# A change to a kernel

A Trainium2 kernel in Tile. Each change is traced through the code before it is run; then its result is given, and at the end why.

## The inputs

From the reference program:

~~~python
D_MODEL = 1024
BATCH = 1
SEQ = 1024
DEPTH = 2
D_MIX = D_MODEL
A_HEADS = 4
A_HEAD_DIM = 64
A_WIDTH = A_HEADS * A_HEAD_DIM
CHUNK = 128
B_HEADS = 8
B_HEAD_DIM = 64
B_WIDTH = B_HEADS * B_HEAD_DIM
DILATED_PAIRS = ((128, 1), (512, 4), (2048, 16))
ROT_DIM = B_HEAD_DIM // 4
ROPE_THETA = 500000.0
C_WIDTH = D_MIX - A_WIDTH - B_WIDTH
SSM_GROUP = 16
SSM_GROUPS = C_WIDTH // SSM_GROUP
SSM_STATE = 64
DT_MIN = 0.001
DT_MAX = 0.1
PROJ_WIDTH = 2 * A_WIDTH + 3 * B_WIDTH + C_WIDTH
N_EXPERTS = 16
N_EXPERT_GROUPS = 4
EXPERTS_PER_GROUP = N_EXPERTS // N_EXPERT_GROUPS
TOP_K = 2
D_EXPERT = D_MODEL // 2
MOE_BLOCK = 128
ALPHA = (2.0 * DEPTH) ** 0.25
BETA = (8.0 * DEPTH) ** -0.25
LN_EPS = 1e-5
NEG_INF = -1e30
kernel_name = 'hybrid_gmlp_dilated_s5_moe_deepnorm'
~~~

The reference program's inputs, by name, type and shape:

~~~text
x: float32 [1, 1024, 1024]
c: float32 [1, 1024]
positions: int32 [1, 1024]
ada_w: float32 [2, 1024, 6144]
ada_b: float32 [2, 6144]
w_in: float32 [2, 1024, 2304]
gm_ln_g: float32 [2, 256]
gm_ln_b: float32 [2, 256]
gm_ws: float32 [2, 4, 128, 128]
gm_bs: float32 [2, 4, 128]
ssm_lam_re: float32 [2, 16, 64]
ssm_lam_im: float32 [2, 16, 64]
ssm_log_dt: float32 [2, 16]
ssm_b_re: float32 [2, 16, 64, 16]
ssm_b_im: float32 [2, 16, 64, 16]
ssm_c_re: float32 [2, 16, 16, 64]
ssm_c_im: float32 [2, 16, 16, 64]
ssm_d: float32 [2, 16, 16]
glu_w: float32 [2, 256, 256]
glu_b: float32 [2, 256]
w_out: float32 [2, 1024, 1024]
ln1_g: float32 [2, 1024]
ln1_b: float32 [2, 1024]
router_w: float32 [1024, 16]
router_bias: float32 [16]
exp_w_gate: float32 [2, 16, 1024, 512]
exp_w_up: float32 [2, 16, 1024, 512]
exp_w_down: float32 [2, 16, 512, 1024]
ln2_g: float32 [2, 1024]
ln2_b: float32 [2, 1024]
~~~

## The kernel

This version passes the check below. Parts that the changes do not touch are left out, as marked.

~~~python
import math
from contextlib import ExitStack
import concourse.bass as bass
import concourse.tile as tile
from concourse import mybir
F32 = mybir.dt.float32
F32R = mybir.dt.float32r
I32 = mybir.dt.int32
AF = mybir.ActivationFunctionType
OP = mybir.AluOpType
AX = mybir.AxisListType
PSUM = bass.MemoryType.PSUM
DRAM = bass.MemoryType.DRAM
ET = mybir.EngineType
T, D, DEPTH = 1024, 1024, 2
NT = T // 128
GRP, CH, ST = 16, 16, 64
NE, FE = 16, 512
# ... lines 19 to 56 left out
class Event:
    def __init__(self, at=None):
        self.at = at
# ... lines 60 to 70 left out
        f, fl, kind = getattr(self._e, name), self._fl, self._kind
# ... lines 72 to 75 left out
class Flow:
    def __init__(self):
        self.now, self.seq, self.idle = 0.0, 0, 0.0
        self.tasks, self.live, self.back, self.key = [], {}, {}, {}
        self.busy = {"act": 0.0, "dve": 0.0, "pool": 0.0, "sp": 0.0, "dma": 0.0}
        self.ready, self.last, self.loose, self.filled = {}, {}, set(), {}
        self.most, self.has, self.of = {}, {}, {}
# ... lines 83 to 114 left out
    def note(self, kind, op, a, k):
# ... lines 116 to 121 left out
        ins = [x for x in aps if not any(x is o for o in outs)]
# ... lines 123 to 126 left out
        self.busy[kind] = t
        self._done(kind, ins, outs, t)
        return t
    def dma(self, q, out, in_, ins=()):
        n = out.tensor.name
        outs = [] if self.last.get(n, 0.0) and self.last[n] == self.ready.get(n, (0.0, ""))[0] == self.filled.get(n) else [out]
        t = max(self.busy[q], self._start(q, [in_, *ins], outs))
        self.busy[q] = t = t + {"sp": 0.06, "act": 0.06, "pool": 1.05}[q]
        size = min(x.shape[0] * _free(x) for x in (out, in_))
        self.busy["dma"] = t = max(self.busy["dma"], t + 0.6) + size * 4 / 345e3
        self._done("dma", [in_, *ins], [out], t + 1.6)
        self.filled[n] = self.last[out.tensor.name]
        return t + 1.8
    def pe(self, us, out, ins, first=True):
# ... lines 141 to 144 left out
    def on(self, *xs):
        return ("until", max(self.ready[x.tensor.name][0] + 0.2 for x in xs))
    def spawn(self, gen, prio=0):
        t = {"g": gen, "p": prio, "n": self.seq, "at": 0.0, "need": None, "send": None, "done": Event()}
        self.seq += 1
        self.tasks.append(t)
        self.tasks.sort(key=lambda t: (t["p"], t["n"]))
        return t["done"]
    def free(self, *tiles):
        for t in tiles:
            n = t.tensor.name
            k = self.key.pop(n)
            g = self.of.pop(n, None)
            if g:
                self.has[g] -= 1
            self.live[k] -= 1
            self.back.setdefault(k, []).append(self.last.get(n, 0.0))
    def _slots(self, t):
        out = []
        for pl in t["need"][1]:
# ... lines 165 to 168 left out
            out += [(x, i, pl) for i, x in enumerate(sorted(b))]
# ... lines 170 to 181 left out
    def _grant(self, t):
        _, _, shape, dt, m = t["need"]
        got = []
        for at, i, pl in self._slots(t)[:m or 1]:
            pool, tag, bufs = pl[:3]
# ... lines 187 to 190 left out
            tl = pool.tile(shape, dt, name=tag, tag=tag, bufs=bufs)
# ... lines 192 to 200 left out
    def run(self, until):
        while any(e.at is None for e in until):
# ... lines 203 to 211 left out
            else:
                assert soon is not None, ["no task can go on"] + [
# ... lines 214 to 219 left out
    def _step(self, t):
# ... lines 221 to 234 left out
        elif r[0] != "go":
            t["need"] = r
RAWS, UNITS, CHUNK = 2, 6, 1024
class Unit:
    def __init__(self, src, pools, n=512, after=None):
        self.src, self.pools, self.n, self.after = src, pools, n, after
        self.loaded, self.ready, self.hold, self.scale = Event(), Event(), None, None
# ... lines 242 to 247 left out
class Trunk:
    def __init__(self, ctx, tc, I, out):
        self.tc, self.nc, self.I, self.out = tc, tc.nc, I, out
        fl = self.fl = Flow()
        self.free = fl.free
        self.v, self.a, self.g = (Eng(fl, e, k) for e, k in (
            (tc.nc.vector, "dve"), (tc.nc.scalar, "act"), (tc.nc.gpsimd, "pool")))
        self.cp = ctx.enter_context(tc.tile_pool(name="consts", bufs=1))
        self.wp = ctx.enter_context(tc.tile_pool(name="w", bufs=1))
        self.ps = ctx.enter_context(tc.tile_pool(name="ps", bufs=1, space=PSUM))
        self.dp = ctx.enter_context(tc.tile_pool(name="dram", bufs=1, space=DRAM))
        self.queue = []
    def pool(self, stack, name, side=None):
        kw = {"side": side} if side else {}
        return stack.enter_context(self.tc.tile_pool(name=name, bufs=1, **kw))
    def bank(self, kinds="B", m=None):
        n = {"A": 3, "B": 2, "Y": 2, "C": 1}
        return ("tile", [(self.ps, "bank" + k, n[k]) for k in kinds], [128, 512], F32, m)
    def tile(self, pool, shape, dt, tag, bufs, m=None):
        return ("tile", [(pool, tag, bufs)], shape, dt, m)
    def dma(self, out, in_, q="sp"):
        {"sp": self.nc.sync, "act": self.nc.scalar, "pool": self.nc.gpsimd}[q].dma_start(out, in_)
        return self.fl.dma(q, out, in_)
# ... lines 271 to 283 left out
        return self.dma(dst, bass.AP(tensor=row.tensor, offset=row.offset,
                                     ap=[[0, dst.shape[0]], [1, dst.shape[-1]]]), q)
    def pace(self, us):
        while self.fl.busy["dve"] > self.fl.now + us:
            yield ("until", self.fl.busy["dve"] - us)
    def calm(self):
        return self.pace(self.slack)
    def split(self, hi, lo, src):
        self.a.activation(hi, src, AF.Copy)
        return self.v.tensor_sub(lo, src, hi.bitcast(F32)) + 0.2
    def rstd(self, tp, var, n=1):
        v = self.v
        mk = lambda s, dt=F32, b=2: tp.tile([128, n], dt, name="rs_" + s, tag=f"rs_{s}{n}", bufs=b)
        a, g, t, y = mk("a"), mk("g", I32), mk("t"), mk("y", F32, 3)
        c2, k = 0.703952253, 2.38924456
        b, e = -1.25 / 0.375 / c2 ** 2, 1.875 / 0.375 / c2 ** 4
        f = 0.375 * c2 ** 5
        v.tensor_scalar(a, var, f ** -2, EPS * f ** -2, op0=OP.mult, op1=OP.add)
        v.tensor_scalar(g, a.bitcast(I32), -0.5, 1595932665.0 - 2.0 ** 31, op0=OP.mult, op1=OP.add)
        z = g.bitcast(F32)
        if n == 1:
            v.tensor_scalar(t, a, z, z, op0=OP.mult, op1=OP.mult)
        else:
            v.tensor_mul(t, a, z)
            v.tensor_mul(t, t, z)
        v.scalar_tensor_tensor(y, t, -k, z, op0=OP.add, op1=OP.mult)
        if n == 1:
            v.tensor_scalar(t, a, y, y, op0=OP.mult, op1=OP.mult)
        else:
            v.tensor_mul(t, a, y)
            v.tensor_mul(t, t, y)
        v.scalar_tensor_tensor(t, t, b, t, op0=OP.add, op1=OP.mult)
        v.scalar_tensor_tensor(y, t, e, y, op0=OP.add, op1=OP.mult)
        return y
    def stats(self, tp, xs, width, junk=None):
        n, nb = len(xs), max(1, width // 512)
        mv = tp.tile([128, n, 2], F32, name="bn_m", tag=f"bn_m{n}", bufs=3)
        for j, x in enumerate(xs):
            if junk is not None and (j or n == 1):
                s = tp.tile([128, 2], F32, name="bn_a", tag="bn_a", bufs=2)
                self.a.activation(junk, x, AF.Copy, accum_out=s[:, 0:1])
                self.a.activation(s[:, 1:2], s[:, 0:1], AF.Copy, scale=-1.0 / (32 * D))
                self.a.activation(mv[:, j, 0:1], s[:, 0:1], AF.Copy, scale=1.0 / D)
                self.a.activation(junk, x, AF.Square, bias=s[:, 1:2], scale=1.0 / 32, accum_out=mv[:, j, 1:2])
                continue
            st = tp.tile([128, nb, 6], F32, name="bn_s", tag="bn_s", bufs=3)
            for k in range(nb):
                self.v.bn_stats(st[:, k], x[:, k * (width // nb):(k + 1) * (width // nb)])
            self.v.bn_aggr(mv[:, j], st.rearrange("p a b -> p (a b)"))
        rs = self.rstd(tp, mv[:, :, 1], n)
        return [(mv[:, j, 0:1], rs[:, j:j + 1]) for j in range(n)]
    def affine(self, dst, x, st, scale, shift, tmp):
        self.v.scalar_tensor_tensor(tmp, x, st[0], scale, op0=OP.subtract, op1=OP.mult)
        self.v.scalar_tensor_tensor(dst, tmp, st[1], shift, op0=OP.mult, op1=OP.add)
    def mm(self, out, l, r, start, stop, us=None, **kw):
        self.nc.tensor.matmul(out, l, r, start=start, stop=stop, **kw)
        n = _free(r)
        if us is None:
            us = n * (1 if l.dtype == F32R and n >= 256 else 4) / 2400
        self.fl.pe(us + 0.003, out, [l, r], start)
    def mm3(self, out, xh, xl, wh, wl, start, stop):
        self.mm(out, xh, wh, start, False)
        self.mm(out, xh, wl, False, False)
        self.mm(out, xl, wh, False, stop)
    def tr(self, out, x, perm=None):
        k = x.shape[0]
        self.nc.tensor.transpose(out, x, self.ident[:k, :k] if perm is None else perm)
        self.fl.pe(0.11, out, [x])
    def tr4(self, pb, xs, perm=None):
        for k, x in enumerate(xs):
# ... lines 354 to 357 left out
    def consts(self):
        nc, cp, v = self.nc, self.cp, self.v
        cc = cp.tile([128, 8], F32, name="cc")
        self.dma(cc, self.I["c"].rearrange("o (p k) -> p (o k)", k=8))
        self.slack = 0.5
        self.csel = cp.tile([128, 8, 32], F32, name="csel")
        v.memset(self.csel, 0.0)
        J = cp.tile([128, 128], I32, name="J")
        self.g.iota(J, pattern=[[1, 128]], base=0, channel_multiplier=-1)
        self.ident = cp.tile([128, 128], F32, name="ident")
        v.tensor_scalar(self.ident, J, 0.0, None, op0=OP.is_equal)
        self.upper = cp.tile([128, 128], F32, name="upper")
        v.tensor_scalar(self.upper, J, 0.0, None, op0=OP.is_ge)
        self.ones = cp.tile([128, 128], F32, name="ones")
        v.memset(self.ones, 1.0)
        self.mask = self.loose(cp.tile([128, 448], F32, name="mask"))
        self.perm = self.loose(cp.tile([128, 2, 128], F32, name="perm"))
        self.rope = self.loose(cp.tile([128, 2, NT, 8], F32, name="rope"))
# ... lines 376 to 380 left out
    def masks(self, tp):
        v = self.v
        mk = lambda s, dt=F32: tp.tile([128, 9], dt, name="mk_" + s)
        Di, b, Df, m, t, M = mk("i", I32), mk("b", I32), mk("f"), mk("m"), mk("t"), mk("M")
# ... lines 385 to 400 left out
    def spread_masks(self, tp):
        R = tp.tile([128, T], F32, name="mk_R")
        self.dma(R, bass.AP(tensor=self.dist.tensor, offset=self.dist.offset, ap=[[1, 128], [1, T]]), "act")
        J = tp.tile([128, 128], I32, name="mk_J")
# ... lines 405 to 410 left out
        pb = yield self.bank()
        self.mm(pb[:, 0:192], X[0], R[:, 0:768:4], True, True)
        self.mm(pb[:, 192:448], X[1], R[:, 768:1024], True, True)
        self.a.activation(self.mask, pb[:, 0:448], AF.Copy)
# ... lines 415 to 417 left out
        mk = lambda s: tp.tile([128, n], F32, name="sc_" + s)
# ... lines 419 to 462 left out
        mk = lambda s: tp.tile([128, n], F32, name=f"ex_{s}{tag}")
# ... lines 464 to 492 left out
    def param_loads(self, tp):
        I = self.I
# ... lines 495 to 505 left out
    def ssm_params(self, tp, R, L0, pos):
        cp, v = self.cp, self.v
# ... lines 508 to 510 left out
        pb = yield self.bank()
# ... lines 512 to 517 left out
        mk = lambda s: tp.tile([128, 16], F32, name=s)
# ... lines 519 to 541 left out
        for n, k0 in ((16, 0), (8, 4)):
            E = self.loose(cp.tile([128, 2, n, 16], F32, name=f"turn{n}"))
# ... lines 544 to 552 left out
        ap = self.ap = cp.tile([128, 2, 9, 16], F32, name="ap")
# ... lines 554 to 561 left out
        apr = self.apr = cp.tile([128, 2, 8, 16], F32, name="apr")
# ... lines 563 to 565 left out
        f = self.f = cp.tile([128, 2, 16], F32, name="fz")
# ... lines 567 to 581 left out
        r8 = self.r8 = cp.tile([128, 16], F32, name="r8")
# ... lines 583 to 588 left out
    def ssm_loads(self, l, tp):
        I = self.I
        tl = lambda s, sh: tp.tile(sh, F32, name="s_" + s, tag="s_" + s, bufs=1)
        B, Cn, Ds = tl("B", [128, 2, 8, 16]), tl("Cn", [128, 2, 2, 64]), tl("Ds", [16, 16, 16])
        for c, (bn, cn) in enumerate((("ssm_b_re", "ssm_c_re"), ("ssm_b_im", "ssm_c_im"))):
            for h in range(2):
                gs = slice(h * 8, h * 8 + 8)
# ... lines 596 to 599 left out
    def ssm_setup(self, l, tp, B, Cn, Ds):
        v = self.v
        tl = lambda s, sh: tp.tile(sh, F32, name="s_" + s, tag="s_" + s, bufs=1)
        yield ("until", self.fl.on(B, Cn, Ds)[1] + 40.0 * l)
        pb = yield self.bank()
# ... lines 605 to 607 left out
        self.a.activation(C.rearrange("p a b c -> p (a b c)"), pb[:, 0:256], AF.Copy)
# ... lines 609 to 615 left out
        v.tensor_mul(Ds, Ds, self.ident[0:16, 0:16][:, None, :].to_broadcast([16, 16, 16]))
# ... lines 617 to 619 left out
    def ssm_quarter(self, l, q, tp, Bb, C, Ds):
        v, S = self.g if l == 0 and q % 2 else self.v, self.ssm[l][q]
        tl = lambda s, sh: self.tile(tp, sh, F32, "s_" + s, 2 - l if s in ("W", "t9") else 1)
        g2 = slice(q * 2, q * 2 + 2)
        G = slice(l * 8 + q * 2, l * 8 + q * 2 + 2)
# ... lines 625 to 641 left out
        at = [self.dma(S[:, 3].rearrange("p (c k n) -> p c k n", c=2, k=2),
                       CA[:, :, :, 1:9].rearrange("p a b c d -> p a b (c d)"))]
        pk2 = yield self.bank("BY", 2)
        for k in range(2):
            for c in range(2):
                for h in range(2):
                    self.mm(pk2[h][0:16, k * 128:k * 128 + 128], Bb[h * 64:h * 64 + 64, c, q * 2 + k],
# ... lines 649 to 651 left out
        for h in range(2):
            self.a.activation(K[:, h * 2:h * 2 + 2].rearrange("p a b -> p (a b)"), pk2[h][0:16, 0:256], AF.Copy)
# ... lines 654 to 668 left out
        pb = yield self.bank()
        self.tr4(pb, [W[:, c, k].rearrange("p a b -> p (a b)") for c in range(2) for k in range(2)])
        self.a.activation(V.rearrange("p a b c -> p (a b c)"), pb, AF.Copy)
# ... lines 672 to 674 left out
        sh = [128, 2, 8, 16]
        ub = [self.turn[1][:, c, :, G].rearrange("p k g -> p g k")[:, :, :, None].to_broadcast(sh) for c in range(2)]
        lb = [self.turn[0][:, c, :, G].rearrange("p k g -> p g k")[:, :, None, :].to_broadcast(sh) for c in range(2)]
# ... lines 678 to 680 left out
        at.append(self.dma(S[:, 0], V.rearrange("p a b c -> p (a b c)")))
        at.append(self.dma(S[:, 1], E.rearrange("p a b c -> p (a b c)")))
        self.ssm_ready[l][q].at = max(at)
        self.free(E, V)
    def ada_first(self):
        I, n = self.I, 1024
        wsrc = I["ada_w"][0].rearrange("(p k) n -> k p n", k=8)
        ws, at = [], {}
        for k in range(8):
# ... lines 690 to 718 stand in the diff
                yield ("until", at[h, k])
                for c in range(2):
                    for q in range(4):
                        self.mm(pb[c][32 * q:32 * q + 32, 0:128], self.csel[:, k],
                                ws[k][:, h, c * 512 + q * 128:c * 512 + q * 128 + 128], k == 0, k == 7, 0.14,
                                tile_position=(0, 32 * q))
                if not h:
                    self.free(ws[k])
                yield ("go",)
            yield self.fl.on(ab)
            for c in range(2):
                o, b = c * 128, (h * 2 + c) * 128
# ... lines 731 to 739 stand in the diff
        yield ("wait", before)
        I, cp = self.I, self.cp
        ws = {}
        def load():
            for l, n in chunks:
                src = I["ada_w"][l].rearrange("(p k) n -> k p n", k=8)
                for k in range(8):
                    w = yield self.tile(cp, [128, 512], F32, "ada_w", 3)
                    self.dma(w, src[k][:, n * 512:n * 512 + 512])
                    ws[l, n, k] = w
        self.fl.spawn(load(), 4)
        for l, n in chunks:
            ab = yield from self.ada_bias(l, n)
            pb = None
            for k in range(8):
# ... lines 755 to 758 left out
                if pb is None:
                    pb = yield self.bank("C")
                self.ada_mm(pb, k, w)
                self.free(w)
            yield from self.ada_end(l, n, ab, pb)
    def ada_bias(self, l, n):
        ab = yield self.tile(self.cp, [128, 128], F32, "ada_b", 1)
        self.g.memset(ab, 0.0)
        self.dma(ab[0:128:32], self.I["ada_b"][l, n * 512:n * 512 + 512].rearrange("(q n) -> q n", q=4))
        return ab
    def ada_mm(self, pb, k, w):
        for q in range(4):
            self.mm(pb[32 * q:32 * q + 32, 0:128], self.csel[:, k], w[:, q * 128:q * 128 + 128],
                    k == 0, k == 7, 0.07, tile_position=(0, 32 * q))
    def ada_end(self, l, n, ab, pb):
        m = yield self.tile(self.cp, [128, 128], F32, "ada_m", 1)
        one = 1.0 if (n // 2) in (1, 2, 4, 5) else 0.0
        self.v.scalar_tensor_tensor(m, pb[:, 0:128], one, ab, op0=OP.add, op1=OP.add)
        self.free(pb, ab)
        yield self.fl.on(m)
        t = self.dma(self.modrow[l, n * 512:n * 512 + 512].rearrange("(q n) -> q n", q=4), m[0:128:32])
        self.free(m)
        self.ada_ready[l][n].at = t
    def mod(self, tp, l, i, tag):
        t = tp.tile([128, D], F32, name="mod", tag=tag, bufs=1)
        ev = Event()
        def g():
            for n in (2 * i, 2 * i + 1):
                yield ("wait", self.ada_ready[l][n])
# ... lines 788 to 793 stand in the diff
            ev.at = self.bcast_load(t, src)
            yield ("go",)
        self.fl.spawn(g(), -1.5)
        return t, ev
    def loader(self, units, before):
        if before:
            yield ("wait", before[0])
        for u in units:
            if u.after:
                yield ("wait", u.after)
            if isinstance(u, Whole):
                u.tile = yield ("tile", u.pools, [128, 2 * CHUNK], F32, None)
                self.dma(u.tile.rearrange("p (k n) -> p k n", n=u.n), u.src())
# ... lines 807 to 811 left out
            self.dma(u.raw.rearrange("p (k n) -> p k n", n=u.n), u.src())
            u.loaded.at = self.fl.on(u.raw)[1]
    def splitter(self, units, before):
        if before:
            yield ("wait", before[1])
        for u in units:
# ... lines 818 to 822 left out
            if u.scale:
                g, last = u.scale
                yield ("wait", g.ready)
                r = u.raw.rearrange("p (k n) -> p k n", n=u.n)
                self.v.tensor_mul(r, r, g.tile[:, None, :].to_broadcast([128, CHUNK // u.n, u.n]))
                if last:
                    self.free(g.tile)
            if u.tile is None:
                u.tile = yield ("tile", u.pools, [128, 2, CHUNK], F32R, None)
            u.ready.at = self.split(u.tile[:, 0], u.tile[:, 1], u.raw)
            self.free(u.raw)
            yield ("go",)
# ... lines 835 to 883 stand in the diff
        return [Unit(lambda u=u: src[u][:, :, c0:c0 + n], [(self.wp, "wu", UNITS)], n) for u in range(8 // kc)]
    def project(self, sets, last=False):
        for i in range(NT):
            yield ("wait", self.hT_ready[i])
            x = self.hT[i]
            for units, n, after in sets:
                kc = CHUNK // n
                pb = yield self.bank("A")
                for j, u in enumerate(units):
                    yield ("wait", u.ready)
                    for k in range(kc):
                        kk = j * kc + k
                        self.mm3(pb[:, :n], x[:, 0, kk], x[:, 1, kk], u.part(0, k), u.part(1, k), kk == 0, kk == 7)
                    if i == NT - 1:
                        self.free(u.tile)
                    if j % 2:
                        yield ("go",)
# ... lines 901 to 903 left out
    def gmlp_setup(self, l, tp):
        I, v = self.I, self.v
        g = self.gm = {}
        mk = lambda s, sh: tp.tile(sh, F32, name="gm_" + s, tag="gm_" + s)
# ... lines 908 to 915 left out
        pb = yield self.bank()
# ... lines 917 to 920 left out
        self.pa_open.at = self.fl.now
    def gmlp(self, l, i, pb):
        yield ("wait", self.pa_open)
        v, g, tp = self.v, self.gm, self.pa
# ... lines 925 to 930 left out
        self.affine(vv, vv, self.stats(tp, [vv], 256)[0], g["lg"], g["lb"], t)
        yield self.fl.on(uv)
        p2 = yield self.bank()
        for h in range(4):
            self.mm(p2[:, h * 64:h * 64 + 64], g["wt"][:, h], vv[:, h * 64:h * 64 + 64], True, True, 0.12)
# ... lines 936 to 940 left out
        p3 = yield self.bank()
        for k in range(2):
            self.tr(p3[:, k * 128:k * 128 + 128], t[:, k * 128:k * 128 + 128])
        at = yield self.tile(tp, [128, 2, 256], F32R, "at", 2)
        self.split(at[:, 0], at[:, 1], p3[:, 0:256])
# ... lines 946 to 955 left out
    def s_after(self, l, i, pb, tp):
        t = yield self.tile(tp, [128, 256], F32, "st", 2)
        self.a.activation(t, pb[:, 0:256], AF.Copy)
# ... lines 959 to 962 left out
    def s_turn(self, l, U, tp):
# ... lines 964 to 969 left out
        for q in range(4):
            o = slice(q * 4, q * 4 + 4)
            src = S0[:, :, q * 64:q * 64 + 64].rearrange("p s (g c) -> p g s c", g=4)
            if q % 2:
                self.v.tensor_copy(U0[:, o], src)
            else:
                self.a.activation(U0[:, o], src, AF.Copy)
        for q in range(4):
            yield ("until", self.fl.on(U0)[1] if q == 0 else 0.0)
            pb = yield self.bank()
# ... lines 980 to 982 left out
    def v_after(self, l, i, pb, vt):
        t = self.a.activation(vt[:, i], pb, AF.Copy)
# ... lines 985 to 993 left out
    def rotate(self, i, pb, scale, tp, dst=None):
        v = self.v
        q = yield self.tile(tp, [128, 512], F32, "q", 2)
        self.a.activation(q, pb, AF.Copy, scale=scale)
# ... lines 998 to 1002 left out
        r = tp.tile([128, 4, 8, 8], F32, name="r", tag="r", bufs=1)
# ... lines 1004 to 1012 left out
        p2 = yield self.bank()
        self.tr4(p2, [q[:, k * 128:k * 128 + 128] for k in range(4)], self.perm[:, 0])
        self.free(q)
        t = self.a.activation(dst, p2.rearrange("p (k t) -> p k t", k=4), AF.Copy)
# ... lines 1017 to 1026 left out
    def s5_quarter(self, l, q, U, Y, sp, ends):
        v = self.v
        fl = lambda a: a.rearrange("p a b -> p (a b)")
        mk = lambda n, sh: self.tile(sp, sh, F32, n, 2)
# ... lines 1031 to 1038 left out
        pb = yield self.bank("YA")
# ... lines 1040 to 1072 left out
        pb = yield self.bank("YA", 2)
# ... lines 1074 to 1089 left out
        I, v = self.I, self.v
        tp = self.pool(stack, "s5", "right")
# ... lines 1092 to 1133 left out
        self.c_ready.at = t
# ... lines 1135 to 1142 left out
        pb = yield self.bank("AY", 2)
# ... lines 1144 to 1164 left out
        at = [c * 128 for c in range((far + 3) // 4)]
# ... lines 1166 to 1232 left out
    def route_consts(self, tp):
        nc, cp, v = self.nc, self.cp, self.v
        mk = lambda s, sh, dt=F32: cp.tile(sh, dt, name="rc_" + s)
        c = self.rc = {}
        it = tp.tile([128, 256], I32, name="rc_it")
        def iota(s, sh, pattern, base=0, mult=0):
# ... lines 1239 to 1284 left out
    def w_out(self, l):
        src = self.I["w_out"][l].rearrange("(h k p) (m n) -> m h p k n", h=4, k=2, m=2)
# ... lines 1287 to 1290 left out
        def load():
            for m, g in enumerate(gates):
                g.tile = yield self.tile(self.cp, [128, 512], F32, "ada_w", 3)
                yield ("wait", self.ada_ready[l][4 + m])
# ... lines 1295 to 1318 left out
    def mix_main(self, l, i, units, m, x, last):
        pb = []
        m4 = m.rearrange("p a (k t) -> p a k t", k=8)
        for hf in range(2):
            b = yield self.bank("A")
            pb.append(b)
            for kh in range(4):
                u = units[hf * 4 + kh]
                yield ("wait", u.ready)
                for k in range(2):
                    kk = kh * 2 + k
# ... lines 1330 to 1339 left out
    def mix_tail(self, l, i, pb, x, last):
        v = self.v
        yield ("wait", self.mp_open)
        tp, bc = self.mp, self.mbc
# ... lines 1344 to 1347 left out
        for hf in range(2):
# ... lines 1349 to 1351 left out
        yield ("wait", bc["lg"][1])
        yield ("wait", bc["lb"][1])
# ... lines 1354 to 1357 left out
        if last:
            st = self.stats(tp, [x], D)
            self.a.activation(xa, x, AF.Copy, scale=ALPHA)
        else:
            st = self.stats(tp, [x], D, xa)
            self.a.activation(xa, x, AF.Copy, scale=ALPHA)
            yield self.fl.on(st[0][1])
        yield ("wait", bc["sc"][1])
        yield ("wait", bc["sh"][1])
# ... lines 1367 to 1398 left out
    def choose(self, j, tp):
        v, c, r = self.v, self.rc, self.rt
        mk = lambda s, *n: tp.tile([128, *n], F32, name="ch_" + s, tag="ch_" + s, bufs=1)
        sc, e12 = r["sc"][:, j:j + 4], r["e"][:, j:j + 4]
        if j == 0:
            v.memset(r["cnt"], 0.0)
        sel, ri, rg = mk("sel", 4, NE), mk("ri", 16, 4), mk("rg", 4, 4)
# ... lines 1406 to 1410 left out
        v.scalar_tensor_tensor(top, ri, 2.0, s4(sel), op0=OP.is_lt, op1=OP.mult)
# ... lines 1412 to 1447 left out
        mk = lambda s, *n: tp.tile([128, *n], F32, name="ce_" + s, tag="ce_" + s, bufs=1)
# ... lines 1449 to 1454 left out
        self.early_on.at = self.fl.on(r["eo"])[1]
# ... lines 1456 to 1458 left out
        mk = lambda s, *n, b=1: tp.tile([128, *n], F32, name="ce_" + s, tag="ce_" + s, bufs=b)
# ... lines 1460 to 1470 left out
        n, at = j + 4, j // 4 * EARLY
# ... lines 1472 to 1480 left out
        pb = yield self.bank()
# ... lines 1482 to 1497 left out
    def place(self, tp, xp):
        v, c, r = self.v, self.rc, self.rt
        mk = lambda s, sh, dt=F32: tp.tile(sh, dt, name="pl_" + s, tag="pl_" + s)
# ... lines 1501 to 1504 left out
        pos, some = mk("pos", [128, 1, n]), mk("some", [128, n])
# ... lines 1506 to 1535 left out
        bc = lambda t: t[:, None, :].to_broadcast([128, NT, NE])
# ... lines 1537 to 1556 left out
        self.ord_ready.at = self.fl.on(r["ord"])[1]
        pb = yield self.bank("YC")
# ... lines 1559 to 1574 left out
        at = mk("at", [128, NBLK])
        v.tensor_copy(at, pb[:, :NBLK])
        self.to_row(r["idx"], at, tp, "pl_t")
        self.idx_ready.at = self.fl.on(r["idx"])[1]
# ... lines 1579 to 1581 left out
        self.wsl_ready.at = self.fl.on(r["wsl"])[1]
        self.free(pb)
        ic, b3, of = mk("ic", [128, NE]), tmp([128, NOVER, NE]), mk("of", [128, NOVER])
# ... lines 1585 to 1609 left out
    def whole_src(self, l, w, h, e):
        src = self.I[("exp_w_gate", "exp_w_up", "exp_w_down")[w]][l]
        src = src.rearrange("e (p h k) n -> e h p (k n)", h=2, k=2 if w == 2 else 4)
# ... lines 1613 to 1630 left out
        ev.tile = yield ("tile", self.xslots, [128, n, 8, 128], dt, None)
# ... lines 1632 to 1642 left out
        for b, ev in enumerate(evs):
# ... lines 1644 to 1658 left out
        ev.at = self.fl.on(ev.tile)[1]
# ... lines 1660 to 1672 left out
    def expert(self, l, lanes, blocks, xes, ends, tp, early=False, keep=False):
# ... lines 1674 to 1676 left out
        for ln in lanes:
# ... lines 1678 to 1719 left out
    def down(self, l, lanes, b, hid, up, tp, work):
# ... lines 1721 to 1743 left out
        for h in range(nu):
# ... lines 1745 to 1747 left out
            for k in range(kc):
                for n in range(2):
                    kk = h * kc + k
# ... lines 1751 to 1787 left out
    def over(self, l, n):
        nc, v, tc, I, r = self.nc, self.nc.vector, self.tc, self.I, self.rt
        with ExitStack() as stk:
            tp = self.pool(stk, "over", "right")
            mk = lambda s, sh, dt=F32, b=1: tp.tile(sh, dt, name="ov_" + s, tag="ov_" + s, bufs=b)
            with tc.For_i(0, n, 1) as i:
# ... lines 1794 to 1806 left out
                bank = lambda: self.ps.tile([128, 512], F32, name="bankB", tag="bankB", bufs=2)
# ... lines 1808 to 1816 left out
                for w, nm in enumerate(("exp_w_gate", "exp_w_up")):
                    o = bank()
                    src = I[nm][l].rearrange("e (p h k) n -> e h p (k n)", h=2, k=4)
                    for hf in range(2):
                        wt = mk("w", [128, 4, 512], F32, 3)
                        nc.sync.dma_start(wt, src[bass.ds(e, 1), hf].rearrange("e p (k n) -> p (e k) n", k=4))
                        for k in range(4):
                            kk = hf * 4 + k
                            nc.tensor.matmul(o, xT[:, kk], wt[:, k], start=kk == 0, stop=kk == 7)
# ... lines 1826 to 1828 left out
                pb = bank()
# ... lines 1830 to 1832 left out
                nc.scalar.activation(hT.rearrange("p a b -> p (a b)"), pb, AF.Copy)
                ys = [bank(), bank()]
                src = I["exp_w_down"][l].rearrange("e (p h k) n -> e h p (k n)", h=2, k=2)
                for hf in range(2):
                    wt = mk("w", [128, 4, 512], F32, 3)
                    nc.sync.dma_start(wt, src[bass.ds(e, 1), hf].rearrange("e p (k n) -> p (e k) n", k=4))
                    for k in range(2):
                        for nn in range(2):
                            kk = hf * 2 + k
                            nc.tensor.matmul(ys[nn], hT[:, kk], wt[:, k * 2 + nn], start=kk == 0, stop=kk == 3)
                y = mk("y", [128, D])
                for nn in range(2):
                    s = slice(nn * 512, nn * 512 + 512)
# ... lines 1846 to 1848 left out
    def leave(self, l, tp):
        v, a, g, I = self.v, self.a, self.g, self.I
        mk = lambda s, sh: tp.tile(sh, F32, name="lv_" + s)
        xs = [mk(f"x{i}", [128, D]) for i in range(NT)]
        lg, lb, junk = mk("lg", [128, D]), mk("lb", [128, D]), mk("junk", [128, D])
        load = lambda i: self.dma(xs[i], self.xa[l][i * 128:i * 128 + 128])
# ... lines 1855 to 1858 left out
        for i in range(4, NT):
            load(i)
        mv, rs, nm = {}, {}, {}
        def begin(*tiles):
            for i in tiles:
                m = mv[i] = mk(f"mv{i}", [128, 2])
                if i % 2:
                    t = mk(f"s{i}", [128, 2])
                    a.activation(junk, xs[i], AF.Copy, accum_out=t[:, 0:1])
                    a.activation(t[:, 1:2], t[:, 0:1], AF.Copy, scale=-1.0 / (32 * D))
                    a.activation(m[:, 0:1], t[:, 0:1], AF.Copy, scale=1.0 / D)
                    a.activation(junk, xs[i], AF.Square, bias=t[:, 1:2], scale=1.0 / 32, accum_out=m[:, 1:2])
                else:
                    t = mk(f"s{i}", [128, 2, 6])
                    for k in range(2):
                        v.bn_stats(t[:, k], xs[i][:, k * 512:k * 512 + 512])
                    v.bn_aggr(m, t.rearrange("p a b -> p (a b)"))
        def scales(*tiles):
            n = len(tiles)
            var, neg = mk(f"var{tiles[0]}", [128, n]), mk(f"neg{tiles[0]}", [128, n])
            for j, i in enumerate(tiles):
                v.tensor_copy(var[:, j:j + 1], mv[i][:, 1:2])
            r = self.rstd(tp, var, n)
            for j, i in enumerate(tiles):
                rs[i], nm[i] = r[:, j:j + 1], neg[:, j:j + 1]
                v.scalar_tensor_tensor(nm[i], mv[i][:, 0:1], -1.0, rs[i], op0=OP.mult, op1=OP.mult)
        def normed(*tiles):
            for i in tiles:
                a.activation(xs[i], xs[i], AF.Identity, bias=nm[i], scale=rs[i])
        def end(i, e):
            x = xs[i]
            if e is None:
                self.affine(x, x, (mv[i][:, 0:1], rs[i]), lg, lb, x)
# ... lines 1892 to 1911 left out
    def prep(self, st, tp, loads, sets):
        yield from self.masks(tp)
        yield from self.ssm_params(tp, *loads)
        st.close()
        with ExitStack() as st:
            yield from self.spread_masks(self.pool(st, "mk", "right"))
        with ExitStack() as st:
            rp = self.pool(st, "rc", "right")
# ... lines 1920 to 1927 left out
        with ExitStack() as st:
            yield from self.ssm_setup(0, self.pool(st, "setup", "right"), *sets)
        with ExitStack() as st:
            z = self.pool(st, "zero", "right").tile([128, D], F32, name="zero")
# ... lines 1932 to 1936 left out
    def emit(self):
        fl, dp = self.fl, self.dp
        self.modrow = dp.tile([DEPTH, 6 * D], F32, name="modrow")
        two = lambda n, sh: [dp.tile(sh, F32, name=f"{n}{l}") for l in range(DEPTH)]
# ... lines 1941 to 1946 left out
        self.ssm_ready = [[Event() for q in range(4)] for l in range(DEPTH)]
        self.ada_ready = [[Event() for n in range(12)] for l in range(DEPTH)]
        self.wpools, self.raws = [(self.wp, "wu", UNITS)], [(self.wp, "raw", RAWS)]
        fl.most = {"w": 5, "x": 4, "m": 1, "e": 2}
# ... lines 1951 to 1954 left out
            self.layer(l)
    def first_units(self, l):
        return [self.w_in(l, 1536), self.w_in(l, 2048, 256), self.w_in(l, 0)]
    def front(self, l):
        I = self.I
        self.lv, self.ln_s = ExitStack(), ExitStack()
        self.vt = self.loose(self.pool(self.lv, "vt", "left").tile([128, NT, 512], F32, name="vt"))
        ln = self.ln = self.pool(self.ln_s, "ln", "left")
# ... lines 1963 to 1971 stand in the diff
        self.a_ready, self.b_ready, self.q_ready, self.k_ready = ev(), ev(), ev(), ev()
        self.hT_ready, self.s_ready, self.mix_done, self.chosen = ev(), ev(), ev(), ev(2)
        self.c_ready, self.b_left, self.left, self.late_left = Event(), [4] * NT, [4, 4], 2 * NT
        self.pa_open, self.kq_open, self.at_open, self.s5_go = ev(4)
        self.vc, self.vc_ready = [None] * 2, ev(2)
        self.hT, self.q = [None] * NT, [None] * NT
        ra, lu, lk, pa_s, kq_s, at_s = (ExitStack() for _ in range(6))
        self.slots = [(self.pool(ra, "hT", "right"), "hT", NT)]
        self.wslots, self.xslots, self.mslots, self.eslots = ([(*self.slots[0], g)] for g in "wxme")
        ln, bc = self.ln, self.bc
        if l == 0:
            st, sb = ExitStack(), ExitStack()
            sets = self.ssm_loads(0, self.pool(sb, "ssm_in", "right"))
            tp = self.pool(st, "prm", "right")
            loads = self.param_loads(tp)
        ins = [fl.spawn(self.enter(l, t, ln, bc), t[0]-2) for t in ((0,), (1,), (2, 3), (4, 5), (6, 7))]
        uv, us, ua = self.w_first
        uk, uq = self.w_in(l, 1024), self.w_in(l, 512)
        if l == 0:
            fl.spawn(self.ada_first(), -1)
            for u in uq:
                u.hold = self.s5_go
            self.weights([u for us in self.w_first for u in us] + uk + uq)
            fl.spawn(self.ada([(0, n) for n in range(4, 12)], self.hT_ready[1]), 4)
            prep = fl.spawn(self.prep(st, tp, loads, sets), 4)
        else:
            fl.spawn(self.ada([(1, n) for n in range(6, 12)], Event(0.0)), 4)
# ... lines 1999 to 2003 left out
        def first():
            yield from self.project([(uv, 512, lambda i, pb: task(vs, self.v_after, l, i, pb, self.vt)),
                                     (us, 256, lambda i, pb: task(tails, self.s_after, l, i, pb, ln))])
# ... lines 2007 to 2017 left out
        mk = fl.spawn(keys(), 5)
# ... lines 2019 to 2027 left out
        fl.run(ins + [m1])
# ... lines 2029 to 2037 left out
        with ExitStack() as st:
            fl.run([fl.spawn(self.s_turn(l, U, self.pool(st, "S0", "right")), 1)])
# ... lines 2040 to 2043 left out
        self.at_open.at = fl.now
        uo = self.w_out(l)
        self.mp_open, self.late, self.mixed = ev(3)
# ... lines 2047 to 2051 left out
        def out():
            for i in range(NT):
                yield from self.mix(l, i, uo, i == NT - 1)
# ... lines 2055 to 2065 left out
        self.mp_open.at = fl.now
        bc = self.mbc = {k: (mp.tile([128, D], F32, name=k), Event()) for k in ("lg", "lb", "sc", "sh")}
        def rows():
            for k, r in (("lg", I["ln1_g"][l]), ("lb", I["ln1_b"][l])):
                bc[k][1].at = self.bcast_load(bc[k][0], r)
            for k, i in (("sc", 4), ("sh", 3)):
                for n in (2 * i, 2 * i + 1):
                    yield ("wait", self.ada_ready[l][n])
                bc[k][1].at = self.bcast_load(bc[k][0], self.modrow[l, i * D:(i + 1) * D])
        fl.spawn(rows(), 4)
        self.ord_ready, self.idx_ready, self.wsl_ready, self.early_on = ev(4)
        self.eidx_ready, self.ew_ready = ev(2), ev(2)
# ... lines 2078 to 2081 left out
        self.weights([u for ps in ORDER for us in zip(*(ue[p] for p in ps)) for u in us])
        fl.most["e"] = 2
        eu = self.early_units(l, [(self.wp, "wu", UNITS)] + self.eslots)
        ends, fx = [], [Event() for _ in range(2 * EARLY)]
        eg = fl.spawn(self.gather_first(l, 0, fx[:EARLY], [(mp, "mx", 5)], None), 3)
        fl.run(self.chosen[:1])
        self.eg2 = [None, Event()]
        def early_row():
            t = yield ("tile", self.eslots, [128, D], F32, None)
            for n in (10, 11):
                yield ("wait", self.ada_ready[l][n])
            self.eg2[0] = t
            self.eg2[1].at = self.bcast_load(t, self.modrow[l, 5 * D:6 * D])
# ... lines 2095 to 2108 left out
        with ExitStack() as st:
            tp = self.pool(st, "exp", "right")
# ... lines 2111 to 2113 left out
            self.g2 = self.mod(tp, l, 5, "g2")
# ... lines 2115 to 2118 left out
            for ps in ORDER:
                bs = range(BASE[ps[0]] // 128, -(-(BASE[ps[-1]] + CAPS[ps[-1]]) // 128))
                xes = [Event() for _ in bs]
                for b, xe in zip(bs, xes):
# ... lines 2123 to 2152 left out
def kernel(**inputs):
# ... lines 2154 to 2157 left out
    arrays, I = {}, {}
    for name in _INS:
        a = np.ascontiguousarray(inputs[name])
        arrays[f"in_{name}_dram"] = a
        I[name] = nc.dram_tensor(f"in_{name}_dram", a.shape, mybir.dt.from_np(a.dtype), kind="ExternalInput").ap()
# ... lines 2163 to 2169 left out
~~~

## The check

Each version is built for the chip and then run in the instruction-level simulator with its race detector on. The run must end, and the outputs must be finite and agree with the reference within bounds. A version can fail by a data race, a semaphore race, a deadlock, NaN or inf, wrong values, a read of memory that it has not written, or a refusal by the build. The simulator fills memory that was never written with NaN and refuses most reads of bytes that still belong to an earlier tile. Tile gives a tile its slot at its first write; tiles of one tag take their slots in the order in which the code first writes them, while other ready work may be reordered; a deadlock over slots is found when the kernel is built. The race detector takes semaphore waits and drains, with what follows from them, as order. Queue order serves between TensorE's matmuls and transposes, except in the row-tile case below; on another engine it does not order a compute instruction's write after an earlier compute instruction's read, whatever the distance. It also counts as data races, when nothing orders them, two engines on one PSUM bank and 32-partition quadrant, reads included; two matmuls from different row tiles of one tiling mode into one bank and quadrant; and two Pool instructions in which different Q7 cores both read or both write the same 16 partitions, the cores being counted from each operand's start partition. A wait on an engine's compute instruction covers its earlier compute instructions. Most reads of SBUF or PSUM bytes last written under another tensor's name are refused, padding included.

## Change 1, to the kernel above

~~~diff
--- before.py
+++ after.py
@@ -690,29 +690,19 @@
             ws.append(self.loose((yield ("tile", self.slots, [128, 2, n], F32, None))))
         ab, *m = yield self.tile(self.cp, [128, 512], F32, "ada_w", 3, 3)
         self.v.memset(ab, 0.0)
-        sel = yield self.tile(self.cp, [128, 128], F32, "ada_m", 1)
-        self.v.memset(sel, 0.0)
-        for q in range(4):
-            self.v.memset(sel[32 * q:32 * q + 1], 1.0)
         self.dma(ab[0:128:32].rearrange("q (n c) -> q n c", n=4),
                  I["ada_b"][0, 0:2 * n].rearrange("(n q c) -> q n c", n=4, q=4), "act")
         for h in (1, 0):
             for k in range(8):
                 at[h, k] = self.dma(ws[k][:, h], wsrc[k][:, h * n:h * n + n])
-        def spread(h):
+        def columns(h):
             t, ev = self.bc["sc" if h else "sh"]
             yield self.fl.on(m[h])
-            pb = yield self.bank("AYB", 4)
-            for q in range(4):
-                r = slice(32 * q, 32 * q + 32)
-                for c in range(2):
-                    self.mm(pb[q][:, c * 128:c * 128 + 128], sel[r], m[h][r, c * 128:c * 128 + 128], True, True, 0.3)
-                    yield ("go",)
-                o = t.rearrange("p (c q n) -> p q c n", c=2, q=4)[:, q]
-                src = pb[q][:, 0:256].rearrange("p (c n) -> p c n", c=2)
-                e = self.v.tensor_copy(o, src) if q % 2 else self.a.activation(o, src, AF.Copy)
-                ev.at = e + 0.2 if q == 3 else None
-            self.free(m[h], *pb)
+            pb = yield self.bank("AY")
+            for c in range(2):
+                self.mm(pb[:, c * 4:c * 4 + 4], m[h][:, c * 128:c * 128 + 128], self.ident[:, 0:128:32], True, True, 0.2)
+            ev.at = self.v.tensor_copy(t, pb[:, 0:8]) + 0.2
+            self.free(m[h], pb)
         for h in (1, 0):
             pb = yield self.bank("AY", 2)
             for k in range(8):
@@ -731,9 +721,9 @@
                 self.v.scalar_tensor_tensor(m[h][:, o:o + 128], pb[c][:, 0:128], float(h), ab[:, b:b + 128],
                                             op0=OP.add, op1=OP.add)
             self.free(*pb)
-            e = self.fl.spawn(spread(h), 0)
+            e = self.fl.spawn(columns(h), -2)
         yield ("wait", e)
-        self.free(ab, sel)
+        self.free(ab)
         yield ("wait", self.hT_ready[1])
         self.slack = 8.0
     def ada(self, chunks, before, late=3.0):
@@ -788,6 +778,12 @@
             ev.at = self.bcast_load(t, self.modrow[l, i * D:(i + 1) * D])
         self.fl.spawn(g(), 0)
         return t, ev
+    def mod_columns(self, l):
+        for i, k in enumerate(("sh", "sc")):
+            t, ev = self.bc[k]
+            for n in (2 * i, 2 * i + 1):
+                yield ("wait", self.ada_ready[l][n])
+            ev.at = self.dma(t, self.modrow[l, i * D:(i + 1) * D].rearrange("(k p) -> p k", p=128), "act")
     def row(self, tp, src, tag):
         t, ev = tp.tile([128, D], F32, name=tag, tag=tag, bufs=1), Event()
         def g():
@@ -835,49 +831,56 @@
     def weights(self, units):
         b = self.queue[-1] if self.queue else None
         self.queue.append((self.fl.spawn(self.loader(units, b), 0), self.fl.spawn(self.splitter(units, b), 1)))
-    def transpose_in(self, i, h):
+    def transpose_in(self, i, h, bc, tp):
+        v, a, b = self.v, self.a, self.fl.busy
         t = self.hT[i] = yield ("tile", self.slots, [128, 2, 8, 128], F32R, None)
         for q in range(2):
             pb = yield self.bank()
             self.tr4(pb, [h[:, (q * 4 + k) * 128:(q * 4 + k + 1) * 128] for k in range(4)])
+            for k in ("sc", "sh"):
+                yield ("wait", bc[k][1])
+            yield self.fl.on(pb)
+            f = yield self.tile(tp, [128, 512], F32, "hf", 2)
+            for k in range(4):
+                kk, o = q * 4 + k, slice(k * 128, k * 128 + 128)
+                sc, sh = bc["sc"][0][:, kk:kk + 1], bc["sh"][0][:, kk:kk + 1]
+                if b["dve"] + 0.5 < b["act"]:
+                    v.tensor_scalar(f[:, o], pb[:, o], sc, sh, op0=OP.mult, op1=OP.add)
+                else:
+                    a.activation(f[:, o], pb[:, o], AF.Identity, bias=sh, scale=sc)
+            self.free(pb)
             o = slice(q * 4, q * 4 + 4)
-            self.split(t[:, 0, o], t[:, 1, o], pb.rearrange("p (k n) -> p k n", k=4))
-            self.free(pb)
+            self.split(t[:, 0, o], t[:, 1, o], f.rearrange("p (k n) -> p k n", k=4))
+            self.free(f)
             yield ("go",)
         self.hT_ready[i].at = self.fl.on(t)[1]
     def enter(self, l, tiles, tp, bc):
         n = len(tiles)
-        xs = yield self.tile(tp, [128, D], F32, "x", 4, n)
+        xs = yield self.tile(tp, [128, D], F32, "x", 5, n)
         for i, x in zip(tiles, xs):
             self.dma(x, (self.I["x"][0] if l == 0 else self.xa[l - 1])[i * 128:i * 128 + 128])
         yield self.fl.on(*xs)
+        junk = tp.tile([128, D], F32, name="junk", tag="junk", bufs=1) if n > 1 else None
         if l:
-            hs = yield self.tile(tp, [128, D], F32, "t", 2, n)
-            junk = hs[-1]
-            st = self.stats(tp, xs, D, junk if n > 1 else None)
+            st = self.stats(tp, xs, D, junk)
             for k in ("lg", "lb"):
                 yield ("wait", bc[k][1])
             for k, x in enumerate(xs):
+                yield from self.pace(1.0)
                 self.affine(x, x, st[k], bc["lg"][0], bc["lb"][0], x)
                 yield ("go",)
             yield self.fl.on(*xs)
             for i, x in zip(tiles, xs):
                 self.dma(self.xres[i * 128:i * 128 + 128], x)
-        else:
-            hs, junk = xs, tp.tile([128, D], F32, name="junk", tag="junk", bufs=1)
-        st = self.stats(tp, xs, D, junk if n > 1 else None)
-        for k in ("sc", "sh"):
-            yield ("wait", bc[k][1])
+        st = self.stats(tp, xs, D, junk)
         for k, x in enumerate(xs):
             yield from self.pace(1.0)
-            self.affine(hs[k], x, st[k], bc["sc"][0], bc["sh"][0], hs[k])
+            self.v.tensor_scalar(x, x, st[k][0], st[k][1], op0=OP.subtract, op1=OP.mult)
             yield ("go",)
-        if l:
-            self.free(*xs)
-        for k, i in enumerate(tiles):
-            yield self.fl.on(hs[k])
-            yield from self.transpose_in(i, hs[k])
-            self.free(hs[k])
+        for i, x in zip(tiles, xs):
+            yield self.fl.on(x)
+            yield from self.transpose_in(i, x, bc, tp)
+            self.free(x)
     def w_in(self, l, c0, n=512):
         kc = CHUNK // n
         src = self.I["w_in"][l].rearrange("(h k p) n -> h p k n", k=kc, p=128)
@@ -1963,9 +1966,9 @@
         self.bc = bc = {}
         if l:
             bc["lg"], bc["lb"] = self.row(ln, I["ln2_g"][l - 1], "lg"), self.row(ln, I["ln2_b"][l - 1], "lb")
-            bc["sc"], bc["sh"] = self.mod(ln, l, 1, "sc"), self.mod(ln, l, 0, "sh")
-        else:
-            bc["sc"], bc["sh"] = ((ln.tile([128, D], F32, name=n), Event()) for n in ("sc", "sh"))
+        bc["sc"], bc["sh"] = ((ln.tile([128, 8], F32, name=n), Event()) for n in ("sc", "sh"))
+        if l:
+            self.fl.spawn(self.mod_columns(l), 0)
     def layer(self, l):
         fl, dp, I = self.fl, self.dp, self.I
         ev = lambda n=NT: [Event() for _ in range(n)]
~~~

### Trace

1. The hunks, in order.
 - `ada_first`: `sel` (tag `ada_m`) goes. `spread(h)` with four banks becomes `columns(h)` with one "AY" bank, two matmuls with N=4 and one copy into `t`, at priority -2.
 - `mod_columns(l)` is new: an "act" DMA of `modrow` into a [128, 8] tile.
 - `transpose_in`: modulation moves after the transpose, through tile `f` (tag `hf`, 2 slots of 2 KiB).
 - `enter`: tag `x` goes from 4 to 5 slots and tag `t` goes. `junk` becomes a plain tile (tag `junk`, bufs=1) for both layers, and rows are normalised in place.
 - `front`: `sc` and `sh` become [128, 8] tiles in both layers, with `mod_columns` spawned for l=1.

2. Does `columns` compute the right thing? `m[h][:, c*128:c*128+128]` is stationary (K=128, M=128). `self.ident[:, 0:128:32]` is moving, with columns 0, 32, 64 and 96. Output[n, q] = m[32q, c*128+n]. Row 32q of block c holds feature c*512 + q*128 + n, because the weight slice is `c * 512 + q * 128`. Column c*4+q is therefore chunk kk with feature kk*128+n. In `transpose_in`, transpose chunk kk has feature kk*128+p on partition p, read with `[:, kk:kk+1]`. First (0), middle (5: c=1, q=1, feature 640) and last (7: 896) all agree.

3. Are the zero-weighted rows of `m` finite? Rows such as 1..31 are multiplied by zero, so NaN there would spread. Each is `pb[c] + ab`. The matmuls write 32 rows per q from `csel[:, k]`, which is 32 wide and memset, and `ab` is memset over all 128 partitions. Only columns 0:256 of `m` are read, and both c blocks are written. All are finite.

4. PSUM bits. The two matmuls have start=True in one bank on columns 0:4 and 4:8. By the Trainium skill (PSUM), the second clears bits but not data, and neither accumulates. Both use the full array, so no row tiles differ. The copy reads `pb[:, 0:8]`, all written. The strided moving operand is legal fp32, and `ident` is written in `consts`.

5. Waits lost with `spread`. `yield self.fl.on(m[h])` stays. `ev.at` is set after the copy is emitted, and readers wait on `bc[k][1]` before emitting reads, so no read of `sc`/`sh` precedes its write in code. `yield ("wait", e)` still waits for h=0 before `ab` is freed; `columns` does not read `ab`. The `ada_m` slot merely frees up.

6. `mod_columns`: the waits are `ada_ready[1][0..1]` for `sh` and `[2..3]` for `sc`, the same events as the old `mod(ln, l, 0)` and `mod(ln, l, 1)`. The rearrange `(k p) -> p k` gives element (p, k) = k*128+p, the same layout as step 2. Both sides are [128, 8]. The last dimension of the source is strided, which lowers to one descriptor per element: 1024 in all, 64 per engine on 16 engines, far below 65,535. The `modrow` write and this read are a tracked dependency on a DRAM tile. Whether the builder wants a permission for strided elements would stand in left-out lines.

7. `transpose_in` arithmetic. `v.tensor_scalar(f, pb, sc, sh, mult, add)` has one PSUM tensor input and two [P,1] fp32 scalars of one dtype. The ACT form is Identity(scale*x+bias), the same value. VectorE and ScalarE may both read one bank, but Tile serialises two engines on one bank. All four slices of `f` are written before `split`. Since (x-mean)*rstd*sc+sh is per feature, it commutes with the transpose. `sc` includes the +1 through `float(h)` for layer 0 and through `one` (n//2 = 1) for layer 1.

8. `f` slots: tag `hf`, 2 slots. Each task takes one after holding a bank, and the holder frees it without taking another resource. Banks: a task holds one B bank while waiting for `f` or for the `sc` event. Could `columns` starve? It asks for "AY" while `transpose_in` uses "B", and `ada_first` takes 2 of the 5 AY banks. No cycle.

9. Space in `ln`. Layer 0 before: x 16 KiB + junk 4 + sc, sh 8 = 28 KiB. After: x 20 + junk 4 + hf 4 = 28 KiB plus two 32-byte columns. Layer 1 before: x 16 + t 8 + sc, sh 8 = 32 KiB; after, 28 KiB plus the columns (lg, lb unchanged). Growth is only tens of bytes in layer 0; the pool total cannot be formed.

10. `x` slots: 5, with requests 1, 1, 2, 2, 2. Tiles 0 to 3 take four, so (4,5) needs the spare plus x0. Grants are all at once, so no hold-and-wait. Is (6,7) satisfied? After x1 and x2 are freed, two slots are free.

11. `junk`, tag with bufs=1. In layer 0, one `stats` call follows the tile() call with no yield, so each junk's uses are contiguous in code. In layer 1, one junk serves `st = self.stats(tp, xs, D, junk)` before the affine and again after it, with yields between. If (4,5) emits its first stats in between, its junk needs the slot of (2,3), which is released only after the second stats of (2,3). Those also write a `bn_a` tile whose first write must follow the one of (4,5), made by the very instruction that writes the new junk. That would be a slot cycle. The old layer 1 had `junk = hs[-1]`, counted by the flow.

12. Does the code order interleave them? (4,5) cannot load before x0 is freed, after both transposes of tile 0. Rough DVE times: stats 1.8 us, affine 2.3, in-place normalise 0.6. Tile 0 frees x0 around 18 to 19 us, and loads of x4 and x5 arrive about 5.5 us later, near 24.5. (2,3), at priority 0, has loads in near 8.5, its affines end near 23.4 and its second stats are emitted near 23.6. That is just before.

13. The next pair: x2 is freed near 32 us, so (6,7) has data near 37.5. (4,5) emits its second stats near 35. Priorities `t[0]-2` favour the older pair in both cases. The splitter at priority 1 could delay (4,5), but the first 6 `wu` units are held through projection, so it has little to do. The margins are one to three microseconds, and the exact costs stand in left-out lines.

14. In-place `tensor_scalar(x, x, ...)` has exact overlap of input and output. The `xres` DMA reads x before that write in code, so Tile orders the write after it. The second stats read the affine result; order is kept.

15. Weighing. Values, PSUM use, first writes and waits close. The riskiest new access is the second use of the single-slot layer-1 `junk`, which fails as a slot deadlock at build if two pairs interleave. It closes only through the late grant in `self.tile(tp, [128, D], F32, "x", 5, n)` together with the priorities. The estimate leans narrowly towards no interleaving; the forecast is a narrow pass, with deadlock as the runner-up.

Verdict before the run: it passes the check (chance of passing: 56 in 100).

### Result

The version deadlocked.

~~~text
DeadlockException: Deadlock detected!
Tile junk_10320 (needed by I-10327, InstActivation from kernel.py::73) is waiting for a slot of tag 'junk' (without tag= or offset=, a tile's tag is its name) of pool 'ln' (bufs=1); all of that tag's slots are held by junk_10168.
Tile ada_b_10553 (needed by I-10554, InstMemset from kernel.py::73) is waiting for a slot of tag 'ada_b' (without tag= or offset=, a tile's tag is its name) of pool 'consts' (bufs=1); all of that tag's slots are held by ada_b_10357.
If the tiles on a line above must be live at the same time, raise bufs= for their tag or give some of them another tag.
  line 2167, in kernel: with tile.TileContext(nc) as tc, ExitStack() as ctx:
~~~

## Trying a fix

Step 11's cycle: `junk_10320` is a younger layer-1 pair's, needed by `I-10327`; `junk_10168` is the older pair's, held for its second `stats`. The `ada_b` line is likely a consequence. A repair can end each `junk` within one `stats` call; a fresh tile does, without more space.

~~~diff
--- before.py
+++ after.py
@@ -873,4 +873,6 @@
             for i, x in zip(tiles, xs):
                 self.dma(self.xres[i * 128:i * 128 + 128], x)
+            if n > 1:
+                junk = tp.tile([128, D], F32, name="junk", tag="junk", bufs=1)
         st = self.stats(tp, xs, D, junk)
         for k, x in enumerate(xs):
~~~

Each `junk` now has its writes inside one `stats` call with no yield, so every release precedes the next first write in code, however the pairs interleave. The tag keeps one slot, so space does not grow. `bn_m2` keeps three slots, and with five `x` slots only two pairs can hold both of their `x` tiles at once. The remaining risk is a second fault that the build stop hid, such as the strided `modrow` DMA or the pacing of other pools. Chance of passing: 85 in 100.

The patched version passed the check.

The run confirms that ending each `junk` within one `stats` call removes the slot cycle; the `ada_b` wait went too. The patched version was not run on a chip. The patch cures the fault and gives up no part of the change. The `rs_y` and `bn_m` tiles are also held across yields outside `Flow`; what keeps them apart is `bufs=3` together with the few tasks that the five granted `x` slots let live at once.

## Why change 1 failed

By the check's own text, tiles of one tag are first written in code order, each needing a free slot. A single slot used again after a yield therefore needs something that keeps other tasks off its tag where, as in step 11, that later use must follow the other task's first write, and `tp.tile` bypasses the grants of `Flow`. The earlier kernel used `junk = hs[-1]` in layer 1, a slot granted and freed through `Flow`; in layer 0 no yield stood between `tile()` and its one `stats`.

On a chip. The build stops while the instructions are being ordered, so no program exists and nothing reaches a chip.

The trace in hindsight. Step 11 found the fault. Steps 12, 13 and 15 then set it aside on estimated times ("The estimate leans narrowly towards no interleaving").

The message shows that two tasks did interleave, so at least one of the orders that steps 12 and 13 estimate is false. Neither step names the new `pace(1.0)` yields in the older pair's affine loop, or its `lg` and `lb` waits. Task priority cannot hold back a younger task while the older one is parked in such a yield.

Nothing printed forces an order. With five `x` slots, (4,5) can run beside (2,3) once x0 is freed, and (6,7) beside (4,5) later. No wait ties one pair's first `stats` to the other's second. An unguarded single slot held across yields should have decided the forecast. Step 15's claim that the access "closes only through the late grant" and the priorities rested on timing. The patched version needs no such timing for `junk`.

To carry over. When a cooperative task keeps a `bufs=1` tile across yields and the flow does not grant that tile, look for a wait that keeps a second task from first-writing the same tag in between. Priorities and estimated times are no such wait.
